# A change to a kernel

A Trainium2 kernel in raw Bass. Each change is traced through the code before it is run; then its result is given, and at the end why.

## The inputs

From the reference program:

~~~python
D_MODEL = 1024
BATCH = 1
SEQ = 256
DEPTH = 1
CHUNK = 64
D_PLE = 256
D_FF = 2816
D_CONV = 512
CONV_WIDTH = 31
N_HEADS_GLA = 4
D_GLA_K = 256
D_GLA_V = 512
HEAD_K = D_GLA_K // N_HEADS_GLA
HEAD_V = D_GLA_V // N_HEADS_GLA
GATE_RANK = 16
GATE_TAU = 16.0
D_MIX = D_CONV + D_GLA_V
D_IN = 2 * D_CONV + 2 * D_GLA_K + 2 * D_GLA_V + GATE_RANK
EPS = 1e-6
SPLIT_POINTS = (
    D_CONV,
    2 * D_CONV,
    2 * D_CONV + D_GLA_K,
    2 * D_CONV + 2 * D_GLA_K,
    2 * D_CONV + 2 * D_GLA_K + D_GLA_V,
    2 * D_CONV + 2 * D_GLA_K + 2 * D_GLA_V,
)
DEPTH_2 = 2
N_MIXERS = 2
N_A_LAYERS = (DEPTH_2 + 1) // 2
N_B_LAYERS = DEPTH_2 // 2
DA_HEADS = 8
DA_HEAD_DIM = 64
DA_V_DIM = 2 * DA_HEAD_DIM
Q_BLOCK = 128
REL_BUCKETS = 32
REL_MAX_EXACT = REL_BUCKETS // 2
REL_MAX_DIST = 128
SGU_CHUNK = 128
SGU_WIDTH = D_MODEL
SGU_GROUPS = 8
SGU_GROUP_DIM = SGU_WIDTH // SGU_GROUPS
N_MOD = 9
NEG_INF = -1e30
_drawn_inputs = setup_inputs
def setup_inputs(seed=0):
    out = dict(first_inputs(seed))
    for name, value in second_inputs(seed + 1).items():
        if name != "x":
            out[name + "_2"] = value
    return out
def setup_inputs(seed=0):
    import zlib
    import numpy as np
    out = dict(_drawn_inputs(seed))
    spreads = {}
    factors = {'conv_b': 3.447,
     'conv_ln_g': 2.671,
     'conv_ln_b': 7.12,
     'gate_b': 4.303,
     'gla_norm': 3.338,
     'ffn2_norm': 3.454,
     'ple_norm': 7.244,
     'ln_ffn1_2': 2.74,
     'ln_ffn2_2': 2.715,
     'attn_q_norm_2': 4.396,
     'attn_k_norm_2': 4.265,
     'attn_lq1_2': 64.0,
     'attn_lk1_2': 4.642,
     'attn_lq2_2': 48.104,
     'attn_subln_2': 12.989,
     'sgu_ln_g_2': 3.65,
     'sgu_ln_b_2': 25.606,
     'sgu_b_s_2': 2.712,
     'attn_lk2_2': 8.0}
    for name, (base, spread) in spreads.items():
        noise = np.random.default_rng([zlib.crc32(name.encode()), seed]).standard_normal(out[name].shape)
        drawn = base * np.exp(spread * noise) if base else spread * noise
        out[name] = __import__('jax').numpy.asarray(drawn.astype(out[name].dtype))
    for name, factor in factors.items():
        out[name] = (out[name] * factor).astype(out[name].dtype)
    return out
~~~

## The kernel

This version passes the check below. Parts that the changes do not touch are left out, as marked.

~~~python
from contextlib import ExitStack
import numpy as np
import concourse.bass as bass
from concourse import mybir
ALU = mybir.AluOpType
ACT = mybir.ActivationFunctionType
F32 = mybir.dt.float32
F32R = mybir.dt.float32r
I32 = mybir.dt.int32
AX_X = mybir.AxisListType.X
P = 128
T = 256
D = 1024
KT = D // P
# ... lines 15 to 17 left out
SLOTS = 3
CH = KT * NC
EPS = 1e-6
CONV = 31
CT = 4
HG = 4
CHUNK = 64
HA = 8
# ... lines 26 to 31 stand in the diff
TINY = 1e-36
ADA_W = 512
ADA_FFN = 9 * D // ADA_W // 2
ADA_PER = KT - 1
GATED = 2 * STEPS
# ... lines 37 to 39 left out
STAGES = [("ffn", FFN_CHUNKS), ("mix", 14), ("ffn", FFN_CHUNKS), ("ple", 5), ("renorm", 0),
          ("ffn", FFN_CHUNKS), ("attn", 16), ("ffn", FFN_CHUNKS), ("renorm", 0),
          ("ffn", FFN_CHUNKS), ("sgu", 12), ("ffn", FFN_CHUNKS), ("renorm", 0)]
BASE = [sum(c for _, c in STAGES[:n]) for n in range(len(STAGES))]
# ... lines 44 to 60 left out
def width(c):
    for n, (kind, count) in enumerate(STAGES):
        if kind == "ffn" and BASE[n] <= c < BASE[n] + count:
            return rows_of(c - BASE[n]) * NC
    return CH
ADA_STEPS = {a: 3 if a % 2 else 2 if a in (8, 14, 20) else 1 for a in range(3, GATED)}
ADA_STEPS.update({23: 4, 24: 3, 26: 4, 27: 3, 29: 4, 30: 3})
_slots = [a for a in sorted(ADA_STEPS) for _ in range(ADA_STEPS[a])]
# ... lines 69 to 74 stand in the diff
                  ("ln_out_2", 16), ("ln_ffn1_2", 16), ("ln_mix_2", 16), ("ln_ffn2_2", 16),
                  ("conv_b", 4), ("conv_ln_g", 4), ("conv_ln_b", 4), ("gla_norm", 4), ("conv_w", 4 * CONV),
# ... lines 77 to 82 left out
SKEW = 384
def two_blocks(nc, a, out):
    with ExitStack() as ctx:
        def sb(name, shape, dt=F32):
            return ctx.enter_context(nc.sbuf_tensor(name, shape, dt))
        def sem(name):
            return ctx.enter_context(nc.semaphore(name))
        raw = sb("raw", [P, SLOTS, CH])
# ... lines 91 to 96 stand in the diff
        ada = sb("ada", [P, 2, 4 * ADA_W])
        ada_acc = [sb(f"ada_acc{i}", [P, ADA_W]) for i in range(2)]
# ... lines 99 to 105 left out
        ones_c = sb("ones_c", [P, P])
        ones_v = sb("ones_v", [P, P])
        ones_1 = sb("ones_1", [P, P])
        eps_col = sb("eps_col", [P, 1])
# ... lines 110 to 131 left out
        cs_hi = sb("cs_hi", [P, KT, T], F32R)
        cs_lo = sb("cs_lo", [P, KT, T], F32R)
# ... lines 134 to 147 stand in the diff
        w_glr = carve(KT * 16).rearrange("p (k n) -> p k n", k=KT)
        top[0] = 0
        conv_y = carve(CT * T).rearrange("p (c t) -> p c t", c=CT)
        q_s, k_s, log_a, e_pos, e_neg, k_exp = (carve(2 * T) for _ in range(6))
        ke_t = carve(2 * T).rearrange("p (a n) -> p a n", a=2)
# ... lines 153 to 159 stand in the diff
        ada_flat = ada[:, :, :].rearrange("p a n -> p (a n)")
        q_dec, k_neg, q_neg, k_pos, k_end = (ada_flat[:, i * 2 * T:(i + 1) * 2 * T] for i in range(5))
        silu_r = ada_flat[:, 10 * T:14 * T].rearrange("p (c t) -> p c t", c=4)
        top[0] = KEPT
        bias_t = carve(HA * SKEW).rearrange("p (h j) -> p h j", h=HA)
        top[0] = 0
        q_raw, k_raw, qk_sq, q_n, k_n = (carve(2 * T) for _ in range(5))
        va = carve(2 * T).rearrange("p (a n) -> p a n", a=2)
        logit = [carve(2 * SKEW).rearrange("p (c j) -> p c j", c=2) for _ in range(2)]
        attn = carve(SKEW)
# ... lines 170 to 185 left out
        v_sum, v_mean, v_var, v_rt, v_rstd = (carve(2) for _ in range(5))
        banks8 = ctx.enter_context(nc.psum_tensor("banks8", [P, 8, 2 * T], F32))
        bank = [banks8[:, i, :] for i in (0, 1, 2, 3, 4, 6, 5, 7)]
        GATE_UP_AT, DOWN_AT = (4, 6, 2), (6, 0, 4, 2)
# ... lines 190 to 193 left out
        skew = nc.dram_tensor("skew_scratch", [HA, P, SKEW], F32).ap()
        raw_in = [sem(f"raw_in{i}") for i in range(SLOTS)]
# ... lines 196 to 201 stand in the diff
        xhi_ready, xs_ready, sq_added = sem("xhi_ready"), sem("xs_ready"), sem("sq_added")
        u_read, u_scaled = sem("u_read"), sem("u_scaled")
        silu_done, gu_ready, guhi_ready, gulo_ready = (sem(s) for s in ("silu_done", "gu_ready", "guhi_ready", "gulo_ready"))
        tile_done, side_added = sem("tile_done"), sem("side_added")
        ada_in = [sem("ada_in0"), sem("ada_in1")]
        gate_copied, gate_summed, up_copied, up_summed = \
            (sem(s) for s in ("gate_copied", "gate_summed", "up_copied", "up_summed"))
        ada_first, ada_step, ada_summed, ada_stored = (sem(s) for s in ("ada_first", "ada_step", "ada_summed", "ada_stored"))
        sq_folded, plain_added = sem("sq_folded"), sem("plain_added")
        cs_t, cs_hi_ready, cs_ready = sem("cs_t"), sem("cs_hi_ready"), sem("cs_ready")
        cols_in, consts_in = sem("cols_in"), sem("consts_in")
        memsets, dve_chain = sem("memsets"), sem("dve_chain")
        out_done = sem("out_done")
        S = {}
        def ev(name):
            if name not in S:
                S[name] = sem(name)
            return S[name]
        block = ctx.enter_context(nc.Block())
        def col(name, i=0):
            at = COLS[name][0] + i
            return cols[:, at:at + 1]
        def modc(layer, m, k, n=1):
            return mod[:, layer, 8 * m + k:8 * m + k + n]
        def norm_cols(n):
            plain = {0: "ffn1_norm", 1: "mix_norm", 2: "ffn2_norm", 3: "ple_norm", 4: "final_norm"}
            if n in plain:
                return (lambda k: col(plain[n], k)), None
            if n in (8, 12):
                return (lambda k: col("ln_out_2", 8 * (n // 12) + k)), None
            layer, j = (0, n - 5) if n < 8 else (1, n - 9)
            if JOINT[n]:
# ... lines 234 to 239 stand in the diff
        def shifts(n):
            return norm_cols(n)[1](0, KT).unsqueeze(2).to_broadcast([P, KT, 2])
# ... lines 242 to 263 left out
        def _(sp):
            def load(c, src):
                s = c % SLOTS
                if c == 0:
                    for g in range(4):
                        sp.dma_start(quarter(g, raw).rearrange("p (k n) -> p k n", k=2), src[:, 2 * g:2 * g + 2, :])\
# ... lines 270 to 276 stand in the diff
                return w[:, at:at + NC].rearrange("(k p) n -> p k n", p=P)
            def over_f(w, at):
                return w[at:at + NC, :].rearrange("(j p) n -> p j n", p=P)
            def load_ada(f, b, half):
                done = b + ADA_FFN * f
                if done:
                    sp.wait_ge(ada_step, ADA_PER * (done - 1) + (ADA_PER if half else 3))
                at = (b + f % 2 * ADA_FFN) * ADA_W
                src = a["ada_w_2"][f // 2, half * 512:(half + 1) * 512, at:at + ADA_W]
                sp.dma_start(ada[:, half, :].rearrange("p (k n) -> p k n", k=4),
                             src.rearrange("(k p) n -> p k n", p=P)).then_inc(ada_in[half], 16)
# ... lines 288 to 294 left out
            def ffn(n):
                gate, up, down = ffn_weights(n)
                f, c0 = FFN_NO[n], BASE[n]
                for i in range(FFN_CHUNKS):
                    if i < GATED:
                        load(c0 + i, over_k((gate, up)[i % 2], i // 2 * NC))
                    else:
                        pair, part = divmod(i - GATED, 3)
# ... lines 303 to 307 left out
                    if i == 4:
                        if f:
                            sp.wait_ge(x_ready, 8 * (n - JOINT[n]))
# ... lines 311 to 317 left out
            for i in range(X_PARTS):
                k = slice(i * KT // X_PARTS, (i + 1) * KT // X_PARTS)
                sp.dma_start(x[:, k, :], a["x"][:, k, :]).then_inc(x_in[i], 16)
            sp.dma_start(cols[:, :], a["cols"]).then_inc(cols_in, 16)
# ... lines 322 to 349 left out
            for k in range(0, KT, KT // X_PARTS):
                sp.wait_ge(x_ready, 8 * (len(STAGES) - 1) + k + KT // X_PARTS)
                sp.dma_start(out[:, k:k + KT // X_PARTS, :], x[:, k:k + KT // X_PARTS, :]).then_inc(out_done, 16)
            sp.wait_ge(out_done, 16 * X_PARTS)
        @block.gpsimd
        def _(pool):
            pool.memset(eps_col[:, :], EPS).then_inc(memsets, 1)
            pool.memset(one_col[:, :], 1.0).then_inc(memsets, 1)
            pool.memset(ones_d[:, :], 1.0 / D).then_inc(memsets, 1)
            pool.memset(ones_c[:, :], 1.0 / (CT * P)).then_inc(memsets, 1)
# ... lines 360 to 368 left out
            pool.dma_start(consts[:, :, :], a["consts"]).then_inc(consts_in, 16)
            pool.wait_ge(ev("rows_copied"), 1)
# ... lines 371 to 378 stand in the diff
                .then_inc(ev("gate_w_in"), 16)
            pool.dma_start(wup[0:16, :], a["gate_w_up"][0]).then_inc(ev("gate_w_in"), 16)
            pool.dma_start(wup[16:17, :], a["gate_b"]).then_inc(ev("gate_w_in"), 16)
# ... lines 382 to 387 stand in the diff
            pool.wait_ge(x_ready, 8 * 2)
            skewed = skew.rearrange("h p j -> (h p j)")
            for lo, n, at in ((SKEW - T, T, 0), (0, P, P)):
                src = bass.AP(skewed.tensor, P - 1 + at, [[SKEW - 1, P], [P * SKEW, HA], [1, n]])
                pool.dma_start(bias_t[:, :, (P if n == T else 0):(P if n == T else 0) + n], src)\
                    .then_inc(ev("bias_in"), 16)
            pool.wait_ge(x_ready, 8 * 8)
            pool.dma_start(ln_rows[:, 0, :], a["sgu_ln_g_2"][0:1, :].to_broadcast([P, D])).then_inc(ev("sgu_in"), 16)
            pool.dma_start(ln_rows[:, 1, :], a["sgu_ln_b_2"][0:1, :].to_broadcast([P, D])).then_inc(ev("sgu_in"), 16)
# ... lines 397 to 400 left out
        def _(act):
            def split(c):
                if c >= TOTAL:
                    return
                s = c % SLOTS
                act.wait_ge(raw_in[s], 16 * (c // SLOTS + 1))
                if c >= SLOTS:
                    act.wait_ge(chunks_done, c - SLOTS + 1)
                act.activation(w_hi[:, s, 0:width(c)], raw[:, s, 0:width(c)], ACT.Copy).then_inc(hi_ready, 1)
            def first_high(g):
                act.wait_ge(first_in[g], 16)
                act.activation(quarter(g, w_hi), quarter(g, raw), ACT.Copy).then_inc(first_hi if g < 3 else hi_ready, 1)
            def square(n, k):
# ... lines 414 to 417 left out
                if n + 1 < len(STAGES) and JOINT[n + 1]:
                    at = 8 * (n // 8) + k
                    act.activation(xn[:, k, :], x[:, k, :], ACT.Square, scale=joint_g[:, at:at + 1]).then_inc(sq_ready, 1)
                else:
                    act.activation(xn[:, k, :], x[:, k, :], ACT.Square).then_inc(sq_ready, 1)
            def plain_square(k):
                act.activation(ub[:, k, :], x[:, k, :], ACT.Square).then_inc(ev("plain_sq"), 1)
            def u_high(n, d, k):
                scale, shift = norm_cols(d)
# ... lines 427 to 431 left out
            def early(n, pair):
# ... lines 433 to 498 left out
            def ffn(n):
# ... lines 500 to 519 left out
                def ada_product(b):
# ... lines 521 to 525 left out
                    act.activation(ada_acc[done % 2][:, :], ada[:, 0, 0:ADA_W], ACT.Identity, scale=c_act[:, 0:1],
                                   bias=zero_col[:, :]).then_inc(ada_first, 1)
# ... lines 528 to 540 left out
                if d:
                    act.wait_ge(u_scaled, 2 * DEF_NO[n] + 1)
                    for j in range(2):
                        half = silu_g[:, j * T:(j + 1) * T]
                        bias = zero_col[:, :] if norm_cols(n)[1] is None else u_bias[:, 0, j, :]
# ... lines 546 to 576 left out
                for a in range(GATED + 1, FFN_CHUNKS):
                    split(c0 + a + 2)
                    if a == GATED + 1 and f == 1:
                        act.wait_ge(ev("p_in"), 16)
                        act.activation(p_hi[:, :, :], ub[:, 0:2, :], ACT.Copy).then_inc(ev("p_hi"), 1)
# ... lines 582 to 584 left out
            def mix(n):
# ... lines 586 to 588 left out
                for pair, s in ((0, c + 4), (1, c + 6)):
                    act.wait_ge(chunks_done, c + 2 * pair + 1)
                    if pair:
                        act.wait_ge(ev("glu_done"), 1)
                    act.activation(silu_g[:, :], bank[1 + 2 * pair][:, :], ACT.Sigmoid).then_inc(ev("conv_sig"), 1)
# ... lines 594 to 597 left out
                act.wait_ge(ev("rows_out"), 16)
                act.activation(q_s, bank[4][:, :], ACT.Copy, scale=HEAD_SCALE).then_inc(ev("qk_copied"), 1)
                split(c + 7)
                act.wait_ge(chunks_done, c + 6)
                act.activation(k_s, bank[5][:, :], ACT.Copy).then_inc(ev("qk_copied"), 1)
                act.wait_ge(ev("glr_done"), 1)
                act.wait_ge(ev("glr_ones"), 1)
                act.activation(glr[0:16, :], bank[MISC][0:16, 0:T], ACT.Copy).then_inc(ev("glr_copied"), 1)
# ... lines 606 to 610 left out
                act.preload_act_table_set(LN_EXP)
                act.activation(e_pos, bank[STAT][:, :], ACT.Abs).then_inc(ev("la_act"), 1)
                act.wait_ge(ev("la_act"), 1)
                act.activation(e_neg, e_pos, ACT.Exp, scale=-1.0).then_inc(ev("la_act"), 1)
                act.wait_ge(ev("la_act"), 2)
                act.activation(e_pos, e_neg, ACT.Ln, bias=one_col[:, :]).then_inc(ev("la_act"), 1)
                split(c + 9)
                act.wait_ge(chunks_done, c + 8)
                act.activation(v_tok[:, 1, :, :], bank[1][:, :].rearrange("p (a n) -> p a n", a=2), ACT.Copy)\
                    .then_inc(ev("v_copied"), 1)
# ... lines 621 to 645 stand in the diff
                    act.wait_ge(ev("o_log"), par + 1)
                    act.activation(r, r, ACT.Exp, scale=-0.5).then_inc(ev("o_rstd"), 1)
# ... lines 648 to 665 stand in the diff
                c = BASE[n]
# ... lines 667 to 680 left out
            def attention(n):
# ... lines 682 to 690 left out
                def turned(i, j):
                    act.wait_ge(ev("turned"), 2 * i + j + 1)
                    act.activation(attn_t, bank[MISC][:, 0:SKEW], ACT.Copy).then_inc(ev("turned_copied"), 1)
                def outs(i):
                    act.wait_ge(ev("pair_done"), i + 1)
                    act.activation(xn[:, 2 * i:2 * i + 2, :], bank[7][:, :].rearrange("p (a n) -> p a n", a=2),
                                   ACT.Copy).then_inc(ev("o_copied"), 1)
                def qk_in(i, which):
# ... lines 699 to 703 left out
                    act.activation((q_raw, k_raw)[which], bank[which][:, :], ACT.Copy).then_inc(ev("qk_raw"), 1)
                    act.activation(qk_sq, bank[which][:, :], ACT.Square).then_inc(ev("qk_sq"), 1)
                def qk_root(i, which):
# ... lines 707 to 709 left out
                    act.activation(rstd[:, :], bank[3][:, :], ACT.Ln, bias=eps_col[:, :]).then_inc(ev("qk_log"), 1)
# ... lines 711 to 817 left out
        def _(dve):
# ... lines 819 to 823 left out
            def split(c):
                if c >= TOTAL:
                    return
                s = c % SLOTS
                dve.wait_ge(hi_ready, c + 1)
                dve.tensor_tensor(w_lo[:, s, 0:width(c)], raw[:, s, 0:width(c)], w_hi[:, s, 0:width(c)].bitcast(F32),
                                  ALU.subtract).then_inc(lo_ready, 1)
# ... lines 831 to 834 left out
            def low(out_lo, t, hi, shift=None):
                if shift is None:
                    return dve.tensor_tensor(out_lo, t, hi.bitcast(F32), ALU.subtract)
                return dve.scalar_tensor_tensor(out=out_lo, in0=t, scalar=shift, in1=hi.bitcast(F32),
                                                op0=ALU.add, op1=ALU.subtract)
            def u_low(m, k):
                scale, shift = norm_cols(m)
# ... lines 842 to 854 left out
            def renormed(n, root):
                scale, _ = norm_cols(n)
# ... lines 857 to 859 left out
            def norm(n):
                scale, shift = norm_cols(n)
# ... lines 862 to 889 left out
            def ffn(n):
# ... lines 891 to 921 left out
                def two_sided(ks):
# ... lines 923 to 925 left out
                    for side in range(2):
                        for k in ks:
# ... lines 928 to 935 left out
                            src = banks8[:, DOWN_AT[k // 2] + k % 2, side * T:(side + 1) * T]
# ... lines 937 to 942 left out
                def early(pair):
# ... lines 944 to 962 left out
                if d:
# ... lines 964 to 968 left out
                    for j in range(2):
                        half = slice(j * T, (j + 1) * T)
                        bias = zero_col[:, :] if norm_cols(n)[1] is None else u_bias[:, 1, j, :]
# ... lines 972 to 983 left out
                for a in range(2, FFN_CHUNKS):
# ... lines 985 to 1003 left out
                    else:
                        pair, part = divmod(a - GATED, 3)
# ... lines 1006 to 1044 left out
            def residual(n, done, banks=range(4), ks=range(KT), adds=True):
                kind = STAGES[n][0]
                layer, j = (0, n - 5) if n < 8 else (1, n - 9)
                for k in ks:
                    if k % 2 == 0:
                        dve.wait_ge(*done(k // 2))
                    src = bank[banks[k // 2]][:, (k % 2) * T:(k % 2 + 1) * T]
# ... lines 1052 to 1057 left out
                    dve.scalar_tensor_tensor(out=x[:, k, :], in0=src, scalar=factor, in1=x[:, k, :],
                                             op0=ALU.mult, op1=ALU.add).then_inc(x_ready, 1)
# ... lines 1060 to 1077 left out
            def modulation(layer, part):
# ... lines 1079 to 1081 left out
                for j, g in list(enumerate(("ln_ffn1_2", "ln_mix_2", "ln_ffn2_2")))[part:2 * part + 1]:
                    at = COLS[g][0] + 8 * layer
                    link(dve.scalar_tensor_tensor(out=a_col[:, layer, 8 * j:8 * j + 8],
                                                  in0=modc(layer, 3 * j + 1, 0, 8), scalar=one_col[:, :],
                                                  in1=cols[:, at:at + 8], op0=ALU.add, op1=ALU.mult))
# ... lines 1087 to 1092 left out
            conv_step = [0]
            def conv(count):
                for _ in range(count):
# ... lines 1096 to 1112 stand in the diff
                c = BASE[n]
# ... lines 1114 to 1156 stand in the diff
                    dve.wait_ge(ev("score_zero"), 2)
                    for i, (m, b) in enumerate(((low_mask, 4 + par), (up_mask, 2 + par))):
                        if i:
                            dve.wait_ge(ev("score_sel"), 2 * par + 1)
# ... lines 1161 to 1167 stand in the diff
                    .then_inc(ev("state"), 1)
                for i, src in ((1, bank[1][:, 0:T]), (2, bank[0][:, T:2 * T])):
                    for h in range(2):
                        dve.wait_ge(ev("state"), 2 * i - 1)
                        dve.scalar_tensor_tensor(out=state[:, i, h, :], in0=state[:, i - 1, h, :],
# ... lines 1173 to 1179 stand in the diff
                        h = 2 * hh + par
                        dve.scalar_tensor_tensor(out=xn[:, 4 + h, :], in0=bank[6 + par][:, hh * T:(hh + 1) * T],
                                                 scalar=col("gla_norm", h), in1=r[:, hh * T:(hh + 1) * T],
                                                 op0=ALU.mult, op1=ALU.mult).then_inc(ev("o_normed"), 1)
                dve.wait_ge(ev("silu_r"), 2)
                dve.wait_ge(ev("o_normed"), 4)
# ... lines 1186 to 1208 stand in the diff
                norm(n)
                split(c + 2)
# ... lines 1211 to 1222 left out
            def attention(n):
                c = BASE[n]
                def scored(i, j):
# ... lines 1226 to 1228 left out
                    for comp in range(2):
                        dve.wait_ge(ev("logits"), e + 1)
                        src = bank[(0 if e == 7 else 4) + comp]
                        dve.scalar_tensor_tensor(out=logit[j][:, comp, :], in0=src[:, 0:SKEW], scalar=HEAD_SCALE,
                                                 in1=bias_t[:, e, :], op0=ALU.mult, op1=ALU.add).then_inc(ev("logit"), 1)
# ... lines 1234 to 1319 left out
            def gating(n):
# ... lines 1321 to 1327 left out
                dve.scalar_tensor_tensor(out=b_pair, in0=b_hi.bitcast(F32), scalar=ident[0:2, 1:2], in1=b_mix,
                                         op0=ALU.mult, op1=ALU.subtract).then_inc(ev("b_pair"), 1)
# ... lines 1330 to 1343 left out
                for t in range(2):
                    dve.wait_ge(ev("v_scaled"), t + 1)
                    dve.tensor_tensor(v_g[:, t, :], v_g[:, t, :], ln_rows[:, 1, :], ALU.add).then_inc(ev("v_norm"), 1)
                split(c + 8)
                def lower(k):
                    dve.wait_ge(cs_hi_ready, 16 + k + 1)
                    low(cs_lo[:, k, :], xn[:, k, :], cs_hi[:, k, :]).then_inc(cs_ready, 1)
# ... lines 1351 to 1368 left out
        def _(pe):
            def mm3(out_, a_hi, a_lo, b_hi, b_lo, start, stop):
                pe.matmul(out_, a_hi, b_hi, start=start, stop=False, skip_group_check=True)
# ... lines 1372 to 1378 stand in the diff
                    for k, nb in [(k, nb) for nb in range(2) for k in range(KT)]:
                        ins = mm3(bank[b][:, nb * T:(nb + 1) * T], wh[:, k, nb * P:(nb + 1) * P],
                                  wl[:, k, nb * P:(nb + 1) * P], hi[:, k, :], lo[:, k, :],
                                  k == 0 and nb == 0, k == KT - 1)
                for k in range(KT) if each is not None else ():
                    halves = [(bank[b][:, nb * T:(nb + 1) * T], slice(nb * P, (nb + 1) * P)) for nb in range(2)]
# ... lines 1385 to 1410 left out
            def first_wide(s, at, hi, lo, n):
                wh, wl = lin(s, w_hi), lin(s, w_lo)
                for k in range(KT):
                    halves = [(banks8[:, at + nb, 0:T], slice(nb * P, (nb + 1) * P)) for nb in range(2)]
                    pe.wait_ge(xhi_ready, SPLIT_AT[n] + k + 1)
                    if n == 0 and k % 2 == 0:
                        pe.wait_ge(first_lo if k < 6 else lo_ready, k // 2 + 1 if k < 6 else 1)
# ... lines 1418 to 1495 left out
            def ffn(n):
# ... lines 1497 to 1550 left out
                for a in range(GATED, FFN_CHUNKS):
                    pair, part = divmod(a - GATED, 3)
# ... lines 1553 to 1569 left out
            def part_wide(s, b, ks, ready, first):
                wh, wl = lin(s, w_hi), lin(s, w_lo)
                for nb in range(2):
                    for k in ks:
                        if ready is not None and nb == 0:
                            pe.wait_ge(cs_ready, ready(k))
                        ins = mm3(bank[b][:, nb * T:(nb + 1) * T], wh[:, k, nb * P:(nb + 1) * P],
# ... lines 1577 to 1588 stand in the diff
                    arrived(c + j)
                    wide((c + j) % SLOTS, j, cs_hi, cs_lo)
            def outputs(c, cs, read=None):
                for j in range(4):
                    arrived(c + j)
                    if read is not None:
                        pe.wait_ge(read[0], read[1] + 2 * j + 2)
                    wide((c + j) % SLOTS, j, cs_hi, cs_lo, (cs_hi_ready, cs_ready, cs) if j == 0 else None)
            def mix(n):
# ... lines 1598 to 1650 left out
                for i in range(3):
                    r = slice(CHUNK * (i % 2), CHUNK * (i % 2) + CHUNK)
                    for h in range(HG):
                        o = bank[i % 2][64 * (h % 2):64 * (h % 2) + 64, (i // 2) * T + (h // 2) * P:(i // 2) * T + (h // 2 + 1) * P]
                        ins = pe.matmul(o, ke_t[r, i // 2, h * 64:(h + 1) * 64],
# ... lines 1656 to 1692 stand in the diff
                pe.wait_ge(ev("p_lo"), 1)
                arrived(c)
                over_two(c % SLOTS, lambda j: p_hi[:, j, :], lambda j: p_lo[:, j, :], True, True)
                for j in range(4):
# ... lines 1697 to 1699 left out
                    wide((c + 1 + j) % SLOTS, 4 + j % 2, xs_hi, xs_lo, (xhi_ready, xs_ready, SPLIT_AT[n]) if j == 0 else None)
# ... lines 1701 to 1904 left out
def kernel(**inputs):
# ... lines 1906 to 1911 left out
    parts = {k: a[k] for k in COLS}
    parts["conv_w"] = a["conv_w"][0].T.reshape(CT, P, CONV).transpose(0, 2, 1)
    for k in ("attn_q_norm_2", "attn_k_norm_2"):
        parts[k] = np.concatenate([a[k][0], a[k][0]])
# ... lines 1916 to 1938 left out
~~~

## The check

Each version is built for the chip and then run in the instruction-level simulator with its race detector on. The run must end, and the outputs must be finite and agree with the reference within bounds. A version can fail by a data race, a semaphore race, a deadlock, NaN or inf, wrong values, a read of memory that it has not written, or a refusal by the build. The simulator fills memory that was never written with NaN and refuses most reads of bytes that still belong to an earlier tile. The race detector takes semaphore waits and drains, with what follows from them, as order. Queue order serves between TensorE's matmuls and transposes, except in the row-tile case below; on another engine it does not order a compute instruction's write after an earlier compute instruction's read, whatever the distance. It also counts as data races, when nothing orders them, two engines on one PSUM bank and 32-partition quadrant, reads included; two matmuls from different row tiles of one tiling mode into one bank and quadrant; and two Pool instructions in which different Q7 cores both read or both write the same 16 partitions, the cores being counted from each operand's start partition. A wait on an engine's compute instruction covers its earlier compute instructions. Most reads of SBUF or PSUM bytes last written under another tensor's name are refused, padding included.

## Change 1, to the kernel above

~~~diff
--- before.py
+++ after.py
@@ -26,6 +26,7 @@
 HEAD_SCALE = CHUNK ** -0.5
 FILL = 2
 LN_EXP = "natural_log_exp_and_others"
+SILU = "silu_and_others"
 NB = 32
 LAMBDA_INIT = 0.2
 FLT_MAX = float(np.finfo(np.float32).max)
@@ -69,6 +70,7 @@
 assert len(_slots) == ADA_PER * ADA_FFN
 ADA_FROM, ADA_HALF, ADA_TO = ([_slots[ADA_PER * b + k] for b in range(ADA_FFN)] for k in (0, 2, ADA_PER - 1))
 ADA_BLOCKS = 2 * ADA_FFN
+POOLED = range(BASE[1] + 4, BASE[1] + 13)
 COLS = {}
 _at = 0
 for _name, _n in [("ffn1_norm", 8), ("mix_norm", 8), ("ffn2_norm", 8), ("ple_norm", 8), ("final_norm", 8),
@@ -91,6 +93,8 @@
         w_hi = sb("w_hi", [P, SLOTS, CH], F32R)
         w_lo = sb("w_lo", [P, SLOTS, CH], F32R)
         x = sb("x_res", [P, KT, T])
+        xs = sb("xs", [P, 2, KT, T + 2], F32R)
+        xs_hi, xs_lo = xs[:, 0, :, 0:T], xs[:, 1, :, 0:T]
         u_bias = sb("u_bias", [P, 2, 2, 1])
         xn = sb("xn", [P, KT, T])
         ub = sb("ub", [P, KT, T])
@@ -134,14 +138,12 @@
         KEPT = 2 * 2 * STEPS * T - 2 * KT * T
         ARENA = KEPT + HA * SKEW
         arena = sb("arena", [P, ARENA])
-        xs = sb("xs", [P, 2, KT, T + 2], F32R)
-        xs_hi, xs_lo = xs[:, 0, :, 0:T], xs[:, 1, :, 0:T]
         top = [KEPT]
         def carve(n, rows=P):
             top[0] += n
             assert top[0] <= ARENA, top[0]
             return arena[0:rows, top[0] - n:top[0]]
-        glu = carve(CT * (T + CONV - 1)).rearrange("p (c t) -> p c t", c=CT)
+        glu = carve(CT * T).rearrange("p (c t) -> p c t", c=CT)
         score = [carve(2 * T).rearrange("p (n t) -> p n t", n=4) for _ in range(2)]
         glr = carve(T, 32)
         wup = carve(T, 32)
@@ -153,7 +155,7 @@
         state = carve(3 * 2 * P).rearrange("p (c h v) -> p c h v", c=3, h=2)
         v_tok = carve(4 * T).rearrange("p (m a n) -> p m a n", m=2, a=2)
         o_rstd = [q_s, e_pos]
-        ln_mean_s, ln_rstd_s = carve(T), carve(T)
+        ln_rstd_s = carve(T)
         cum_end = carve(8)
         decay = carve(8)
         assert top[0] <= KEPT
@@ -196,6 +198,7 @@
         first_in = [sem(f"first_in{g}") for g in range(3)] + [raw_in[0]]
         first_hi, first_lo = sem("first_hi"), sem("first_lo")
         hi_ready, lo_ready, chunks_done = (sem(s) for s in ("hi_ready", "lo_ready", "chunks_done"))
+        pool_lo_ready = sem("pool_lo_ready")
         x_in = [sem(f"x_in{i}") for i in range(X_PARTS)]
         x_ready, sq_ready, ss_ready = sem("x_ready"), sem("sq_ready"), sem("ss_ready")
         log_ready, rstd_ready, t_ready = sem("log_ready"), sem("rstd_ready"), sem("t_ready")
@@ -234,6 +237,10 @@
                 return (lambda k: joint_a[:, 8 * layer + k:8 * layer + k + 1]), \
                     (lambda k, size=1: modc(layer, 3 * j, k, size))
             return (lambda k: a_col[:, layer, 8 * j + k:8 * j + k + 1]), (lambda k, size=1: modc(layer, 3 * j, k, size))
+        def low_part(c):
+            if c in POOLED:
+                return pool_lo_ready, c - POOLED[0] + 1
+            return lo_ready, c + 1 - (len(POOLED) if c > POOLED[-1] else 0)
         def deferred(n):
             m = n + 1 if n < len(STAGES) and STAGES[n][0] == "renorm" else n
             return m if m in DEFER else None
@@ -270,7 +277,7 @@
                             .then_inc(first_in[g], 16)
                     return
                 if c >= SLOTS:
-                    sp.wait_ge(lo_ready, c - SLOTS + 1)
+                    sp.wait_ge(*low_part(c - SLOTS))
                 sp.dma_start(raw[:, s, 0:width(c)].rearrange("p (k n) -> p k n", k=src.shape[1]), src)\
                     .then_inc(raw_in[s], 16)
             def over_k(w, at):
@@ -371,8 +378,6 @@
             pool.dma_start(bias_rows, rows).then_inc(ev("rows_out"), 16)
             pool.wait_ge(ev("rows_out"), 16)
             pool.dma_start(skew, bias_rows.unsqueeze(1).to_broadcast([HA, P, SKEW])).then_inc(ev("skew_out"), 16)
-            pool.memset(glu[:, :, 0:CONV - 1], 0.0).then_inc(ev("glu_pad"), 1)
-            pool.wait_ge(ev("glu_pad"), 1)
             pool.memset(glr, 1.0).then_inc(ev("glr_ones"), 1)
             pool.wait_ge(ev("glr_ones"), 1)
             pool.dma_start(w_glr, a["w_in"][0][:, 2560:2576].rearrange("(k p) n -> p k n", p=P))\
@@ -382,6 +387,11 @@
             for par in range(2):
                 pool.memset(score[par], 0.0).then_inc(ev("score_zero"), 1)
                 pool.wait_ge(ev("score_zero"), par + 1)
+            for c in POOLED:
+                s = c % SLOTS
+                pool.wait_ge(hi_ready, c + 1)
+                pool.tensor_tensor(w_lo[:, s, :], raw[:, s, :], w_hi[:, s, :].bitcast(F32), ALU.subtract)\
+                    .then_inc(pool_lo_ready, 1)
             pool.wait_ge(x_ready, 8 * 2)
             pool.dma_start(ub[:, 0:2, :], a["p"]).then_inc(ev("p_in"), 16)
             pool.wait_ge(ev("skew_out"), 16)
@@ -621,25 +631,41 @@
                 act.wait_ge(ev("cum_done"), 1)
                 act.activation(e_pos, bank[MISC][:, :], ACT.Exp).then_inc(ev("e_done"), 1)
                 act.activation(e_neg, bank[MISC][:, :], ACT.Exp, scale=-1.0).then_inc(ev("e_done"), 1)
-                split(c + 10)
                 act.wait_ge(ev("cum_end"), 1)
                 for i in range(8):
                     act.activation(k_exp[:, i * CHUNK:(i + 1) * CHUNK], bank[MISC][:, i * CHUNK:(i + 1) * CHUNK],
                                    ACT.Exp, scale=-1.0, bias=cum_end[:, i:i + 1]).then_inc(ev("k_exp"), 1)
                 act.activation(decay, cum_end, ACT.Exp).then_inc(ev("decay"), 1)
+                split(c + 10)
                 for m in range(2):
                     act.wait_ge(chunks_done, c + 9 + m)
                     act.activation(silu_r[:, 2 * m:2 * m + 2, :], bank[2 + m][:, :].rearrange("p (a n) -> p a n", a=2),
                                    ACT.Silu).then_inc(ev("silu_r"), 1)
-                    split(c + 11 + m)
-                act.preload_act_table_set(LN_EXP)
+                    if m == 0:
+                        split(c + 11)
                 act.wait_ge(ev("ke_turned"), 1)
                 act.activation(ke_t, bank[STAT][:, :].rearrange("p (a n) -> p a n", a=2), ACT.Copy)\
                     .then_inc(ev("ke_copied"), 1)
+                split(c + 12)
+                act.preload_act_table_set(LN_EXP)
+                act.wait_ge(ev("ln_centred"), 1)
+                act.activation(conv_y, ub[:, 0:4, :], ACT.Square).then_inc(ev("ln_sq"), 1)
                 for par in range(2):
                     act.wait_ge(ev("o_done"), par + 1)
                     act.activation(ub[:, 4 + 2 * par:6 + 2 * par, :], bank[6 + par][:, :].rearrange("p (a n) -> p a n", a=2),
                                    ACT.Square).then_inc(ev("o_sq"), 1)
+                act.wait_ge(ev("ln_var"), 1)
+                act.activation(ln_rstd_s, bank[3][:, 0:T], ACT.Ln, bias=eps_col[:, :]).then_inc(ev("ln_log"), 1)
+                act.wait_ge(ev("ln_log"), 1)
+                act.activation(ln_rstd_s, ln_rstd_s, ACT.Exp, scale=-0.5).then_inc(ev("ln_rstd"), 1)
+                act.preload_act_table_set(SILU)
+                for k in range(CT):
+                    act.wait_ge(ev("ln_t"), k + 1)
+                    act.activation(xn[:, k, :], conv_y[:, k, :], ACT.Silu, scale=col("conv_ln_g", k),
+                                   bias=col("conv_ln_b", k)).then_inc(ev("ln_silu"), 1)
+                    act.wait_ge(ev("ln_silu"), k + 1)
+                    act.activation(cs_hi[:, k, :], xn[:, k, :], ACT.Copy).then_inc(cs_hi_ready, 1)
+                act.preload_act_table_set(LN_EXP)
                 for par, r in enumerate(o_rstd):
                     act.wait_ge(ev("o_ms"), par + 1)
                     act.activation(r, bank[4 + par][:, :], ACT.Ln, bias=eps_col[:, :]).then_inc(ev("o_log"), 1)
@@ -648,18 +674,6 @@
                 for h in range(HG):
                     act.wait_ge(cs_t, h + 1)
                     act.activation(cs_hi[:, 4 + h, :], xn[:, 4 + h, :], ACT.Copy).then_inc(cs_hi_ready, 1)
-                act.wait_ge(ev("ln_centred"), 1)
-                act.activation(conv_y, ub[:, 0:4, :], ACT.Square).then_inc(ev("ln_sq"), 1)
-                act.wait_ge(ev("ln_var"), 1)
-                act.activation(ln_rstd_s, bank[3][:, T:2 * T], ACT.Ln, bias=eps_col[:, :]).then_inc(ev("ln_log"), 1)
-                act.wait_ge(ev("ln_log"), 1)
-                act.activation(ln_rstd_s, ln_rstd_s, ACT.Exp, scale=-0.5).then_inc(ev("ln_rstd"), 1)
-                for k in range(CT):
-                    act.wait_ge(ev("ln_t"), k + 1)
-                    act.activation(xn[:, k, :], conv_y[:, k, :], ACT.Silu, scale=col("conv_ln_g", k),
-                                   bias=col("conv_ln_b", k)).then_inc(ev("ln_silu"), 1)
-                    act.wait_ge(ev("ln_silu"), k + 1)
-                    act.activation(cs_hi[:, k, :], xn[:, k, :], ACT.Copy).then_inc(cs_hi_ready, 1)
                 for j in range(1, 4):
                     split(c + 12 + j)
             def ple(n):
@@ -1096,17 +1110,16 @@
                     i = conv_step[0]
                     if i >= CT * CONV:
                         return
-                    pair, j, k = i // (2 * CONV), (i % (2 * CONV)) // 2, i % 2
+                    pair, back, k = i // (2 * CONV), (i % (2 * CONV)) // 2, i % 2
                     k += 2 * pair
-                    src = glu[:, k, j:j + T]
-                    w = col("conv_w", k * CONV + j)
-                    if j == 0:
+                    src, y = glu[:, k, 0:T - back], conv_y[:, k, back:T]
+                    w = col("conv_w", k * CONV + CONV - 1 - back)
+                    if back == 0:
                         dve.wait_ge(ev("glu_done"), pair + 1)
-                        ins = dve.tensor_scalar(conv_y[:, k, :], src, w, col("conv_b", k), ALU.mult, ALU.add)
+                        ins = dve.tensor_scalar(y, src, w, col("conv_b", k), ALU.mult, ALU.add)
                     else:
                         dve.wait_ge(ev("conv_step"), i - 1)
-                        ins = dve.scalar_tensor_tensor(out=conv_y[:, k, :], in0=src, scalar=w, in1=conv_y[:, k, :],
-                                                       op0=ALU.mult, op1=ALU.add)
+                        ins = dve.scalar_tensor_tensor(out=y, in0=src, scalar=w, in1=y, op0=ALU.mult, op1=ALU.add)
                     ins.then_inc(ev("conv_step"), 1)
                     conv_step[0] += 1
             def mix(n):
@@ -1114,43 +1127,40 @@
                 split(c + 2)
                 split(c + 3)
                 def gated(pair):
-                    dve.wait_ge(ev("glu_pad"), 1)
+                    dve.wait_ge(ev("rows_out"), 16)
                     dve.wait_ge(ev("conv_sig"), pair + 1)
                     dve.wait_ge(chunks_done, c + 2 * pair + 2)
-                    dve.tensor_tensor(glu[:, 2 * pair:2 * pair + 2, CONV - 1:],
+                    dve.tensor_tensor(glu[:, 2 * pair:2 * pair + 2, :],
                                       bank[2 * pair][:, :].rearrange("p (a n) -> p a n", a=2),
                                       silu_g[:, :].rearrange("p (a n) -> p a n", a=2), ALU.mult)\
                         .then_inc(ev("glu_done"), 1)
+                def folded(k):
+                    dve.wait_ge(ev("conv_step"), 2 * CONV * (k // 2 + 1))
+                    if k == 1:
+                        ins = dve.tensor_tensor(ub[:, 0, :], conv_y[:, 0, :], conv_y[:, 1, :], ALU.add)
+                    else:
+                        dve.wait_ge(ev("conv_folded"), k - 1)
+                        ins = dve.tensor_tensor(ub[:, 0, :], ub[:, 0, :], conv_y[:, k, :], ALU.add)
+                    ins.then_inc(ev("conv_folded"), 1)
                 gated(0)
-                conv(4)
-                split(c + 4)
-                conv(10)
-                split(c + 5)
-                conv(5)
+                conv(CONV)
                 gated(1)
-                conv(3)
-                split(c + 6)
-                conv(10)
-                split(c + 7)
-                conv(12)
-                split(c + 8)
-                conv(16)
+                conv(CONV)
+                folded(1)
+                conv(29)
                 dve.wait_ge(ev("la_act"), 3)
                 dve.scalar_tensor_tensor(out=log_a, in0=bank[STAT][:, :], scalar=zero_col[:, :], in1=e_pos,
                                          op0=ALU.min, op1=ALU.subtract).then_inc(ev("log_a"), 1)
-                conv(2)
-                split(c + 9)
-                conv(8)
+                conv(10)
                 dve.wait_ge(ev("e_done"), 2)
                 dve.tensor_copy(cum_end, bank[MISC][:, :].rearrange("p (i t) -> p i t", t=CHUNK)[:, :, CHUNK - 1])\
                     .then_inc(ev("cum_end"), 1)
                 dve.wait_ge(ev("qk_copied"), 2)
                 for o, i0, i1 in ((q_dec, q_s, e_pos), (k_neg, k_s, e_neg), (q_neg, q_s, e_neg), (k_pos, k_s, e_pos)):
                     dve.tensor_tensor(o, i0, i1, ALU.mult).then_inc(ev("qk_scaled"), 1)
-                split(c + 10)
                 dve.wait_ge(ev("k_exp"), 8)
                 dve.tensor_tensor(k_end, k_s, k_exp, ALU.mult).then_inc(ev("k_end"), 1)
-                conv(14)
+                conv(CT * CONV)
                 dve.wait_ge(consts_in, 16)
                 for par in range(2):
                     dve.wait_ge(ev("scored"), par + 1)
@@ -1161,7 +1171,8 @@
                         dve.copy_predicated(score[par], m.bitcast(I32).unsqueeze(1).to_broadcast([P, 4, P]),
                                             bank[b][:, :].rearrange("p (n t) -> p n t", n=4)).then_inc(ev("score_sel"), 1)
                     if par == 0:
-                        conv(4)
+                        folded(2)
+                        folded(3)
                 dve.wait_ge(ev("kv_done"), 1)
                 dve.wait_ge(ev("decay"), 1)
                 dve.tensor_copy(state[:, 0, :, :], bank[0][:, 0:T].rearrange("p (h v) -> p h v", h=2))\
@@ -1173,7 +1184,21 @@
                                                  scalar=decay[:, 4 * h + i:4 * h + i + 1],
                                                  in1=src[:, h * P:(h + 1) * P], op0=ALU.mult, op1=ALU.add)\
                             .then_inc(ev("state"), 1)
-                conv(CT * CONV)
+                dve.wait_ge(ev("ln_mean"), 1)
+                dve.tensor_tensor(ub[:, 0:4, :], conv_y, bank[1][:, T:2 * T].unsqueeze(1).to_broadcast([P, 4, T]),
+                                  ALU.subtract).then_inc(ev("ln_centred"), 1)
+                dve.wait_ge(ev("ln_sq"), 1)
+                dve.tensor_tensor(conv_y[:, 0:2, :], conv_y[:, 0:2, :], conv_y[:, 2:4, :], ALU.add)\
+                    .then_inc(ev("ln_sq_folded"), 1)
+                dve.wait_ge(ev("ln_sq_folded"), 1)
+                dve.tensor_tensor(conv_y[:, 0, :], conv_y[:, 0, :], conv_y[:, 1, :], ALU.add)\
+                    .then_inc(ev("ln_sq_folded"), 1)
+                dve.wait_ge(ev("ln_rstd"), 1)
+                for k in range(CT):
+                    dve.tensor_tensor(conv_y[:, k, :], ub[:, k, :], ln_rstd_s, ALU.mult).then_inc(ev("ln_t"), 1)
+                for k in range(CT):
+                    dve.wait_ge(cs_hi_ready, k + 1)
+                    low(cs_lo[:, k, :], xn[:, k, :], cs_hi[:, k, :]).then_inc(cs_ready, 1)
                 for par, r in enumerate(o_rstd):
                     dve.wait_ge(ev("o_rstd"), par + 1)
                     for hh in range(2):
@@ -1186,23 +1211,8 @@
                 for h in range(HG):
                     dve.tensor_tensor(xn[:, 4 + h, :], xn[:, 4 + h, :], silu_r[:, h, :], ALU.mult).then_inc(cs_t, 1)
                 for h in range(HG):
-                    dve.wait_ge(cs_hi_ready, h + 1)
+                    dve.wait_ge(cs_hi_ready, 4 + h + 1)
                     low(cs_lo[:, 4 + h, :], xn[:, 4 + h, :], cs_hi[:, 4 + h, :]).then_inc(cs_ready, 1)
-                split(c + 11)
-                dve.wait_ge(ev("ln_mean"), 1)
-                dve.tensor_copy(ln_mean_s, bank[3][:, 0:T]).then_inc(ev("ln_mean_copied"), 1)
-                dve.wait_ge(ev("ln_mean_copied"), 1)
-                dve.tensor_tensor(ub[:, 0:4, :], conv_y, ln_mean_s.unsqueeze(1).to_broadcast([P, 4, T]), ALU.subtract)\
-                    .then_inc(ev("ln_centred"), 1)
-                split(c + 12)
-                dve.wait_ge(ev("ln_rstd"), 1)
-                dve.wait_ge(ev("ln_sq"), 1)
-                dve.wait_ge(ev("ln_var"), 1)
-                for k in range(CT):
-                    dve.tensor_tensor(conv_y[:, k, :], ub[:, k, :], ln_rstd_s, ALU.mult).then_inc(ev("ln_t"), 1)
-                for k in range(CT):
-                    dve.wait_ge(cs_hi_ready, 4 + k + 1)
-                    low(cs_lo[:, k, :], xn[:, k, :], cs_hi[:, k, :]).then_inc(cs_ready, 1)
                 projected(n, c + 10)
             def ple(n):
                 c = BASE[n]
@@ -1372,7 +1382,7 @@
                 pe.matmul(out_, a_hi, b_lo, start=False, stop=False, skip_group_check=True)
                 return pe.matmul(out_, a_lo, b_hi, start=False, stop=stop, skip_group_check=True)
             def arrived(c):
-                pe.wait_ge(lo_ready, c + 1)
+                pe.wait_ge(*low_part(c))
             def wide(s, b, hi, lo, each=None):
                 wh, wl = lin(s, w_hi), lin(s, w_lo)
                 if each is None:
@@ -1577,12 +1587,10 @@
                                   wl[:, k, nb * P:(nb + 1) * P], cs_hi[:, k, :], cs_lo[:, k, :],
                                   first and nb == 0 and k == ks[0], not first and k == ks[-1])
                 return ins
-            def outputs_in_parts(c, parts, early, late, ready, between):
+            def outputs_in_parts(c, parts, early, late, ready):
                 for j in range(parts):
                     arrived(c + j)
                     part_wide((c + j) % SLOTS, j, early, ready if j == 0 else None, True)
-                    if j == 1 and between is not None:
-                        between()
                 for j in range(parts):
                     part_wide((c + j) % SLOTS, j, late, ready if j == 0 else None, False).then_inc(chunks_done, 1)
                 for j in range(parts, 4):
@@ -1656,37 +1664,33 @@
                                         v_tok[r, h // 2, i // 2, (h % 2) * P:(h % 2 + 1) * P],
                                         start=(i < 2 and h < 2), stop=True, skip_group_check=True)
                 ins.then_inc(ev("kv_done"), 1)
+                pe.wait_ge(ev("conv_folded"), 3)
+                pe.matmul(bank[1][:, T:2 * T], ones_c[:, :], ub[:, 0, :], start=True, stop=True, skip_group_check=True)\
+                    .then_inc(ev("ln_mean"), 1)
                 for par in range(2):
-                    r = slice(64 * par, 64 * par + 64)
                     pe.wait_ge(ev("score_sel"), 2 * par + 2)
                     for hh in range(2):
                         for t in range(2):
                             pe.matmul(bank[6 + par][:, hh * T + t * P:hh * T + (t + 1) * P],
                                       v_tok[:, hh, t, par * P:(par + 1) * P], score[par][:, 2 * hh + t, :],
                                       start=(hh == 0 and t == 0), stop=False, skip_group_check=True)
-                    pe.wait_ge(ev("state"), 5)
+                pe.wait_ge(ev("state"), 5)
+                for par in range(2):
+                    r = slice(64 * par, 64 * par + 64)
                     for hh in range(2):
                         for i in range(1, 4):
                             at = hh * T + i * CHUNK
                             ins = pe.matmul(bank[6 + par][:, at:at + CHUNK], state[r, i - 1, hh, :],
                                             q_dec[r, at:at + CHUNK], start=False, stop=True, skip_group_check=True)
                     ins.then_inc(ev("o_done"), 1)
+                pe.wait_ge(ev("ln_sq_folded"), 2)
+                pe.matmul(bank[3][:, 0:T], ones_c[:, :], conv_y[:, 0, :], start=True, stop=True, skip_group_check=True)\
+                    .then_inc(ev("ln_var"), 1)
                 for par in range(2):
                     pe.wait_ge(ev("o_sq"), par + 1)
                     pe.matmul(bank[4 + par][:, :], ones_v[:, :], ub[:, 4 + 2 * par:6 + 2 * par, :], start=True, stop=True,
                               skip_group_check=True).then_inc(ev("o_ms"), 1)
-                pe.wait_ge(ev("conv_step"), CT * CONV)
-                for k in range(CT):
-                    ins = pe.matmul(bank[3][:, 0:T], ones_c[:, :], conv_y[:, k, :], start=(k == 0), stop=(k == CT - 1),
-                                    skip_group_check=True)
-                ins.then_inc(ev("ln_mean"), 1)
-                def variance():
-                    pe.wait_ge(ev("ln_sq"), 1)
-                    for k in range(CT):
-                        ins = pe.matmul(bank[3][:, T:2 * T], ones_c[:, :], conv_y[:, k, :], start=(k == 0),
-                                        stop=(k == CT - 1), skip_group_check=True)
-                    ins.then_inc(ev("ln_var"), 1)
-                outputs_in_parts(c + 10, 3, range(4, KT), range(4), lambda k: k - 3 if k >= 4 else k + 5, variance)
+                outputs_in_parts(c + 10, 3, range(4), range(4, KT), lambda k: k + 1)
             def ple(n):
                 c = BASE[n]
                 norm(n, True)
~~~

### Trace

1. The hunks, in order.
   - Adds `SILU`.
   - Adds `POOLED`, chunks BASE[1]+4 to BASE[1]+12.
   - Moves `xs` earlier in SBUF.
   - Shrinks `glu` from CT*286 to CT*256 columns.
   - Drops `ln_mean_s`.
   - Adds semaphore `pool_lo_ready` and helper `low_part`; the sync queue's `load` and PE's `arrived` now use it.
   - Pool: removes the `glu` pad memset and adds nine subtractions raw - w_hi into w_lo.
   - ACT `mix`: moves splits c+10 and c+12 and puts the layer norm before `o_log`.
   - DVE `conv`: unpadded taps using `back`.
   - DVE `mix`: no splits for c+4 to c+12, new `folded`, layer norm earlier, mean read from `bank[1][:, T:2 * T]`, new `ln_sq_folded`, and low parts in the order 0-3 then 4-7.
   - PE `mix`: mean matmul into bank 1 right after `kv_done`, `state` wait hoisted, variance into bank 3 columns 0:T, and `outputs_in_parts` with early and late swapped.

2. `low_part` counts. With c the mix base, chunk c+3 gives lo_ready c+4, chunk c+4 gives pool 1, chunk c+12 gives pool 9, and chunk c+13 gives lo_ready c+14-9 = c+5, the next DVE increment. DVE still splits c+2 and c+3. Later splits by `projected` are left out. The printed counts agree.

3. Are Pool's accesses ordered? Pool waits `hi_ready` at chunk+1. ACT raised it after `raw_in` and after `chunks_done` at chunk-2, so raw has landed and PE has left the w_lo slot. The next load of that raw slot waits on `low_part`. ACT's next write of w_hi waits on `chunks_done`, which follows PE's `arrived` wait on Pool. Width is CH for mix chunks, so `w_lo[:, s, :]` matches. The operands are all in SBUF, legal for Pool. This closes.

4. Could the Pool loop stall something behind it? What follows waits `x_ready` 16, the end of mix. The loop needs `hi_ready` for c+12, from `split(c + 12)`, which waits `chunks_done` c+10. Chunk c+9 is the last before that, and `silu_r` m=1 already waits for the same value. `split(c + 11)` waits c+9, already met at m=0. No cycle appears.

5. Convolution arithmetic. Formerly tap j read padded glu[t+j], which is input t+j-30. With back = 30-j, `src = glu[:, k, 0:T - back]` feeds `conv_y[:, k, back:T]` with weight column CONV-1-back = j. First trip: back 0, weight 30, the full row is written with the bias. Last trip: back 30, weight 0, 226 columns. The result is the same sum, with the zeros omitted. The wait `conv_step` i-1 covers step i-2, the same row's predecessor. Counts: 31+31 = 62, then 29+10 = 101, then the rest to 124. `folded(1)` waits for 62, exactly reached, and `gated(1)` precedes step 62. This closes.

6. The pad memset also ordered `glu` behind Pool's `rows_out` wait. `gated` now waits `rows_out` 16 itself. No printed read touches the removed pad. Any leftover wait on `glu_pad` would be in left-out lines; none is printed.

7. The mean. `folded(2)` and `folded(3)` wait 124 and `conv_folded` 1 and 2. Rows 0+1, +2, +3 go to ub[:, 0, :], and PE waits `conv_folded` 3, then one matmul with `ones_c` sums over partitions. The value is right. DVE rewrites ub only after `ln_mean`.

8. Is bank 1 free when PE writes the mean? The printed kv loop puts i=0 in bank 0 columns 0:T, i=1 in bank 1 columns 0:T, and i=2 in bank 0 columns T:2T. Columns T:2T of bank 1 hold nothing still needed, so there is no byte overlap. The start flag clears only the bank's bits; the Trainium skill's PSUM page says data stays. The kv values survive.

9. Bank sharing is another question. DVE reads that bank in `for i, src in ((1, bank[1][:, 0:T]), ...)`, on all 128 partitions. PE writes `bank[1][:, T:2 * T]`, also on 128 partitions. The PSUM page says two engines on one bank and quadrant collide even at disjoint columns. Is there an order between them?
   - PE: raise `kv_done`; wait `conv_folded` 3; mean matmul raises `ln_mean`.
   - DVE: at par 0, `score_sel` 1 and 2, `folded(2)`, `folded(3)` bringing `conv_folded` to 3; at par 1, wait `scored` 2, `score_sel` 3 and 4; wait `kv_done` 1 and `decay` 1; state copy from bank 0; wait `state` 1; two reads of bank 1; later, wait `ln_mean`.

10. Direction mean before read: DVE would need a wait, before the reads, on something PE raised at or after the mean matmul. `kv_done` is raised before it. The printed PE code after `kv_done` raises only `ln_mean`, `o_done`, `ln_var`, `o_ms` and chunk completions, so `scored` 2 comes from before `kv_done`. `decay` comes from ACT ahead of its waits on the mean. None covers the mean.

11. Direction read before mean: PE would need a wait on `state` 3 or later before the matmul. It waits only `conv_folded` 3, which DVE raises before the state reads. The wait `state` 5 comes after the mean matmul. So neither direction is ordered. The same hole applies to the partial order through ACT, since ACT's `ln_centred` wait depends on `ln_mean`. In the earlier version the mean went to bank 3 after the last `conv_step`, issued after the state operations. This is an unordered pair.

12. The remaining bank uses. Variance in bank 3 follows `ln_sq_folded` 2, later than DVE's mask read of bank 3. ACT's Ln waits `ln_var`. DVE's mean read of bank 1 is followed by `ln_centred`, `ln_sq` and `ln_sq_folded`, so the output matmuls into bank 1 are later. These close.

13. Cycle check of the norm. The mean needs `conv_folded`. `o_done` needs `state` 5, which DVE raises before waiting on `ln_mean`. ACT squares, then serves `o_sq`; PE waits `ln_sq_folded`, which DVE raises after `ln_sq`. ACT's `ln_rstd` leads to DVE's `ln_t` and then to `cs_hi_ready` 1-4. DVE raises `cs_ready` 1-4, then handles heads with `cs_hi_ready` 5-8. `ready` is k+1, matching. The `conv_y` row 0 rewrite follows `ln_rstd`, hence `ln_var`. No deadlock or value fault.

14. Weighing: the arithmetic, counts and slots hold. The one fault is PE's mean matmul in bank 1 against DVE's state reads of bank 1, unordered on every schedule because no semaphore joins them. The detector counts that as a data race. The forecast is a PSUM bank conflict in `mix`.

Verdict before the run: it fails with a data race (chance of passing: 5 in 100).

### Result

The version failed with a data race.

~~~text
PsumBankConflict: PSUM bank conflict (core 0): DVE READ(banks8) and the earlier PE WRITE(banks8) both use PSUM bank 1, partitions 0-31, and nothing orders them: the earlier instruction is PE instruction #1650 and engine DVE is only synchronized with PE instructions through #1649.
Prior Instruction I-8180 :  PE Matmult wait:S[conv_folded]>=3 out=[dt.float32@banks8_set+768:[[4096, 128], [1, 256]]] in=[dt.float32@ub_set:[[2048, 128], [1, 256]], dt.float32@ones_c_set:[[128, 128], [1, 128]]] start_tensor_calc=True stop_tensor_calc=True tile_size=(128, 128) tile_position=(0, 0)  update:S[ln_mean]++1
Current Instruction I-4105 : DVE TensorScalarPtr wait:S[state]>=1 out=[dt.float32@arena_set+4864:[[10240, 128], [1, 128]]] in=[dt.float32@arena_set+4608:[[10240, 128], [1, 128]], dt.float32@arena_set+6665:[[10240, 128], [1, 1]], dt.float32@banks8_set+512:[[4096, 128], [1, 128]]] op0=AluOpType.mult reverse0=False op1=AluOpType.add reverse1=False apply_transpose=False is_tensor_scalar_addr=False is_scalar_tensor_tensor=True is_tensor_tensor_scan=False negate_second_output=False  update:S[state]++1
~~~

## Trying a fix

Steps 9 to 11 found this: PE #1650 is the mean matmul at `banks8_set+768`, and the DVE read at `banks8_set+512` is the `state` update from `bank[1][:, 0:T]`. PE must wait for `state` 3, the last bank 1 read, before writing the mean.

~~~diff
--- before.py
+++ after.py
@@ -1666,4 +1666,5 @@
                 ins.then_inc(ev("kv_done"), 1)
                 pe.wait_ge(ev("conv_folded"), 3)
+                pe.wait_ge(ev("state"), 3)
                 pe.matmul(bank[1][:, T:2 * T], ones_c[:, :], ub[:, 0, :], start=True, stop=True, skip_group_check=True)\
                     .then_inc(ev("ln_mean"), 1)
~~~

The copy raises `state` to 1 and the two bank 1 reads raise it to 3, so both precede the mean. DVE reaches them with `kv_done`, `decay` and the score selections, none of which needs the mean. Counts 4 and 5 follow DVE's own wait for 3, so the semaphore stays ordered. The remaining risk is a hidden fault: `folded(1)` writes `ub` earlier than before, and any earlier users of it, like the splits in `projected`, would be in left-out lines. Chance of passing: 84 in 100.

The patched version passed the check.

The pass confirms that the added wait orders the state reads before the mean matmul, and it cures the fault; the patched version was not run on a chip. "Must" goes too far: a DVE wait for `ln_mean` before those reads would order the pair too. Nor is the `state` 3 read "the last bank 1 read": the centring reads `bank[1][:, T:2 * T]` later. PE's score matmuls now queue behind the wait; the mean could follow `state` 5 instead.

## Why change 1 failed

The rule that decides the case is that two engines' accesses to one PSUM bank and quadrant that nothing orders conflict even at disjoint columns, by the stated check and the Trainium skill's PSUM page. A wait for the matmul's operand orders only what DVE issued up to that operand.

The earlier kernel was protected: it wrote the mean to bank 3 after waiting for `conv_step` 124, reached only after DVE's state operations.

On a chip, if the two accesses overlap in time, the PSUM page gives status 1004 and mostly wrong data for the reader. How often they overlap was not run.

The trace in hindsight. Steps 9 to 11 decided it: same bank and quadrants, then neither direction ordered. The recount agrees: `low_part` gives c+4, 1, 9 and c+5; the conv steps reach 62, 101 and 124; `state` reaches 3 after the two state reads of bank 1 and 5 at the end. Step 10 places `scored` 2 before `kv_done`, although the lines that raise it are left out; the message bears out that DVE had no later knowledge of PE. The patched version passed with Pool's subtractions, the unpadded convolution and the reordered norm unchanged. For the simulator that bears out these hunks taken together, with the `projected` splits that step 2 left open; no run tested them one by one.

To carry over. When a matmul result is moved into another PSUM bank or issued earlier, list every other engine's access to that bank and quadrant, disjoint columns included, and find a semaphore that orders each against the new write. A wait for the matmul's own operand does not cover reads which that engine issues after raising it.
